# A change to a kernel

A Trainium2 kernel in raw Bass. Each change is traced through the code before it is run; then its result is given, and at the end why.

## The inputs

From the reference program:

~~~python
D_MODEL = 1024
BATCH = 1
SEQ = 512
DEPTH = 2
CHUNK = 64
Q_BLOCK = 128
MLA_HEADS = 8
MLA_NOPE = 64
MLA_ROPE = 32
MLA_V = 64
Q_LORA = 384
KV_LORA = 256
ROPE_THETA = 10000.0
FOX_HEADS = 8
FOX_HEAD_DIM = 64
CONV_CHANNELS = 512
CONV_WIDTH = 31
FFN_HIDDEN = -(-8 * D_MODEL // (3 * 256)) * 256
N_BRANCHES = 3
RMS_EPS = 1e-6
LN_EPS = 1e-5
IN_SIZES = (
    Q_LORA,
    KV_LORA,
    MLA_ROPE,
    FOX_HEADS * FOX_HEAD_DIM,
    FOX_HEADS * FOX_HEAD_DIM,
    FOX_HEADS * FOX_HEAD_DIM,
    FOX_HEADS,
    2 * CONV_CHANNELS,
    N_BRANCHES * D_MODEL,
)
IN_WIDTH = int(sum(IN_SIZES))
IN_SPLITS = [int(v) for v in np.cumsum(IN_SIZES)[:-1]]
kernel_name = "hybrid_mla_fox_conformer_gated"
~~~

The reference program's inputs, by name, type and shape:

~~~text
x: float32 [1, 512, 1024]
positions: int32 [1, 512]
norm_mix_g: float32 [2, 1024]
w_in: float32 [2, 1024, 6312]
b_gate: float32 [2, 3072]
q_norm_g: float32 [2, 384]
w_uq: float32 [2, 384, 768]
kv_norm_g: float32 [2, 256]
w_ukv: float32 [2, 256, 1024]
b_forget: float32 [2, 8]
dw_kernel: float32 [2, 31, 512]
dw_bias: float32 [2, 512]
conv_ln_g: float32 [2, 512]
conv_ln_b: float32 [2, 512]
w_bo_a: float32 [2, 512, 1024]
w_bo_b: float32 [2, 512, 1024]
w_bo_c: float32 [2, 512, 1024]
w_out: float32 [2, 1024, 1024]
norm_ffn_g: float32 [2, 1024]
w_ffn_gate: float32 [2, 1024, 2816]
w_ffn_up: float32 [2, 1024, 2816]
w_ffn_down: float32 [2, 2816, 1024]
final_norm_g: float32 [1024]
~~~

## The kernel

This version passes the check below. Parts that the changes do not touch are left out, as marked.

~~~python
from contextlib import ExitStack, contextmanager
import numpy as np
import concourse.bass as bass
from concourse import mybir
F32 = mybir.dt.float32
F32R = mybir.dt.float32r
BF16 = mybir.dt.bfloat16
I32 = mybir.dt.int32
ALU = mybir.AluOpType
ACT = mybir.ActivationFunctionType
AX_X = mybir.AxisListType.X
P = 128
DEPTH, D, T = 2, 1024, 512
DT = D // P
TT = T // P
Q_LORA, KV_LORA = 384, 256
NOPE, ROPE, VDIM, HEADS = 64, 32, 64, 8
PAIRS = HEADS // 2
CONV, TAPS = 512, 31
CT = CONV // P
FFN = 2816
FT = FFN // P
THETA = 10000.0
RMS_EPS, LN_EPS = 1e-6, 1e-5
MLA_SCALE = (NOPE + ROPE) ** -0.5
FOX_SCALE = NOPE ** -0.5
CHUNK_MASK = 64
MASKED = -1e30
C_Q = 0
C_KV = C_Q + Q_LORA
C_KR = C_KV + KV_LORA
C_QB = C_KR + ROPE
C_KB = C_QB + HEADS * NOPE
C_VB = C_KB + HEADS * NOPE
C_F = C_VB + HEADS * NOPE
C_CONV = C_F + HEADS
C_GATE = C_CONV + 2 * CONV
IN_WIDTH = C_GATE + 3 * D
PARAMS = (("norm_mix_g", 8), ("norm_ffn_g", 8), ("b_gate", 24), ("q_norm_g", 3), ("kv_norm_g", 2), ("dw_bias", 4),
          ("conv_ln_g", 4), ("conv_ln_b", 4))
R_MIX, R_FFN, R_BG, R_Q, R_KV, R_DWB, R_LNG, R_LNB = (sum(n for _, n in PARAMS[:i]) for i in range(8))
ROWS = sum(n for _, n in PARAMS)
G_ROWS = [DEPTH * sum(n for _, n in PARAMS[:i]) + (DT if i else 0) for i in range(8)]
PARAM_ROWS = DEPTH * ROWS + DT
MISC = ROPE + HEADS
CONV_CH, LAT_CH, UP_CH, QKV_CH, MERGE_CH, OUT_CH, FFN_CH, DOWN_CH = 8, 8, 8, 12, 48, 8, 44, 24
CHUNKS = CONV_CH + LAT_CH + UP_CH + QKV_CH + MERGE_CH + OUT_CH + FFN_CH + DOWN_CH
TILES = 8 + 6 + 14 + 12 + 48 + 8 + 44 + 8
EVENTS = 8 + 8 + 15 + 12 + 48 + 8 + 44 + 24
EVACS = TILES - 10
UP_COPIES = 10
BANKS = 4
SCORE_BANKS = 3
STEPS = 2 * HEADS * TT
RAW, SPLIT = 4, 2
DOWN_K = (8, 8, 6)
RAW_CREDIT, EVAC_CREDIT, EXP_CREDIT, TURN_CREDIT, O_CREDIT, STD_CREDIT = RAW, BANKS, SCORE_BANKS, 2, 1, 1
CONV_TAPS = (0, 0, 1, 1, 2, 2, 1, 0)
UP_TAPS = (0, 0, 1, 1, 0, 3, 1, 1)
LN_TURNS = 3
PASS2_TURNS = D // P // 2
CENTRE = ((), (0, 1), (2, 3), ())
SWISH = ((), (0, 1), (2, 3), ())
OC_LOW = ((), (0,), (1, 2), (3,))
FEED = ("v0", "q0", "k0", "v1", "q1", "k1", "v2", "q2", "k2", "v3", "q3", "k3", "g0", "g1", "g2", "g3", "g4", "g5")
FEED_STEPS = (4, 3, 3, 4, 3, 4, 3, 4, 3, 3, 4, 3, 4, 3, 4, 3, 4, 3)
FEED_END = [sum(FEED_STEPS[:n + 1]) - 1 for n in range(len(FEED))]
FEED_UNITS = [u for n in FEED_STEPS for u in {3: (3, 3, 2), 4: (2, 2, 2, 2)}[n]] + [3, 3]
GATES_AHEAD = 3
V_TURN_STEPS = {12: 0, 20: 1, 28: 2, 36: 3}
PASS1 = [(3, c) for c in range(4)] + [(j, c) for j in range(GATES_AHEAD) for c in (2, 3)] + [(j, c) for j in range(4, 8) for c in range(4)]
PASS1_TAPS = [3, 3, 2, 2] + [1] * 5 + [2, 5, 3, 1, 0]
STEP_TAPS = [1 + (g % 3 == 1) for g in range(62)] + [1, 1]
TAP_LIST = [(0, k) for k in range(sum(CONV_TAPS) + sum(UP_TAPS))]
# ... lines 75 to 77 left out
P_AT = (0, P, 3 * P, 6 * P)
FOX_ORDER = ((0, 0, 0), (1, 0, P), (0, 3, 2 * P), (1, 3, 6 * P), (0, 1, 0), (1, 1, 2 * P), (0, 2, 4 * P), (1, 2, 7 * P))
CUM_ROWS = 32 + HEADS
CUM_HI = ROPE
P_T_STEP = 3 * P
P_T_SIZE = 3 * P_T_STEP + T
CHUNK_LIST = (
# ... lines 85 to 95 left out
RING_COUNTS = [16 * sum(c[3] for c in CHUNK_LIST[i::RAW]) for i in range(RAW)]
SQUARES, FEEDS = 5 + CT + 2 * DT, 5 + CT + DT + DT + FT + DT
LAT_AT = {2: (0, 1), 3: (2,), 4: (3, 4)}
LAST = (len(PASS1) + 16 + 8 + FFN // P * 2 + 8) % BANKS
UP_TILES = (1, 1, 2, 2, 2, 2, 0, TT)
UP_EVENTS = (1, 1, 2, 2, 2, 2, 1, TT)
HALVES = [(i + ROPE // 2) % ROPE for i in range(ROPE)]
MISC_AT = [16 * sum(c[3] for c in CHUNK_LIST[i % RAW:i + 1:RAW]) for i in (6, 7)]
LAT, CONVS, UP, QKV, MERGE, MERGE2, OUT, FF, DOWN = 0, 8, 16, 24, 36, 68, 84, 92, 136
X_BLOCKS = 4
WARM = (8, 4)
X_TILES = DT // X_BLOCKS
X_COPIES = (4, 5, 3, 2, 6, 7)
X_EARLY = 2
OWN = 1 + 1 + 4 + 2 + STEPS + DT + 1 + FT
TWO_PI = 2 * np.pi
ROUND = 1.5 * 2.0 ** 23
PI_PARTS = (6.28125, 4058 / 2.0 ** 21, 3.0199160e-7)
PI_DOWN = 3.1415925
def split_views(kind, size, to, of):
    return [(to[:, 0:size], of[:, 0:size])]
def step_of(g):
    pair, s = g // 8, g % 8
    return (pair, s // 4, s % 4, P_AT[s % 4]) if pair < PAIRS else (pair, *FOX_ORDER[s])
def score_slot(g):
    return (g + 2) % SCORE_BANKS
def tile_of(t, j):
    return t[:, bass.ds(j, 1), :].rearrange("p a t -> p (a t)")
class Count:
    def __init__(self, start=0):
        self.n, self.dyn = start, 0
    def add(self, by=1):
        self.n += by
        return self.value
    @property
    def value(self):
        return self.dyn + self.n
@contextmanager
def repeat(eng, times, per):
    with eng.Fori(0, times) as i:
        old = [(c, c.n, c.dyn) for c, _ in per]
        for c, by in per:
            if by:
                c.dyn = c.dyn + i * by
        yield i
        for (c, by), (_, n, _) in zip(per, old):
            assert c.n - n == by, f"a turn adds {c.n - n}, not {by} ({[k for k, (q, _) in enumerate(per) if q is c]})"
        for (c, by), (_, n, dyn) in zip(per, old):
            c.n, c.dyn = n + by * times, dyn
def layers(per):
    for l in range(DEPTH):
        old = [c.n for c, _ in per]
        yield l
        for (c, by), n in zip(per, old):
            assert l == DEPTH - 1 or c.n - n == by, f"a layer adds {c.n - n}, not {by}"
def trunk(nc, dram, out):
    KB = 1024
    base = nc.sbuf_base + (-nc.sbuf_base) % 64
    free = [base]
    def at(name, off, shape, dt=F32):
        return nc.alloc_sbuf_tensor_at(name, shape, dt, offset=off)
    def sb(name, shape, dt=F32):
        size = int(np.prod(shape[1:])) * (2 if dt == BF16 else 4)
        t = at(name, free[0], shape, dt)
        free[0] += size + (-size) % 32
        assert free[0] <= nc.sbuf_usable_end, (name, free[0] - nc.sbuf_usable_end)
        return t
# ... lines 163 to 174 left out
    tmp = [sb(f"tmp{i}", [P, T]) for i in range(4)]
    u_off = free[0]
    u_pad = sb("u_pad", [P, CT, TAPS - 1 + T])
    out_g = [at(f"out_g{i}", u_off + 2 * i * KB, [P, T]) for i in range(4)]
    c_off = free[0]
    c_acc = sb("c_acc", [P, CT, T])
    ones = sb("ones", [P, P])
    ident = sb("ident", [P, P])
    ident_b = sb("ident_b", [P, P], BF16)
    mask_b = sb("mask_b", [P, P], BF16)
    params = sb("params", [P, PARAM_ROWS])
    par = sb("par", [P, ROWS + DT])
    dwk = sb("dwk", [P, CT, DEPTH * TAPS])
    dwk_l = sb("dwk_l", [P, CT, TAPS])
    b_f = sb("b_f", [P, DEPTH])
    exp_sink = sb("exp_sink", [P, 1])
# ... lines 191 to 197 left out
    cum_x = sb("cum_x", [P, T], F32R)
# ... lines 199 to 209 left out
    p_b = at("p_b", r0 + 72 * KB, [P, 10 * P])
# ... lines 211 to 232 left out
    x_diag = x_acc
# ... lines 234 to 249 left out
    x_rows = at("x_rows", r0, [P, TT, D])
    out_rows = at("out_rows", r0, [P, TT, D])
    par_rows = at("par_rows", r0 + 16 * KB, [P, P])
    dw_rows = at("dw_rows", r0 + 17 * KB, [P, CONV])
    const_sb = at("const_sb", r0 + 20 * KB, [P, 3 * P + 2])
# ... lines 255 to 257 left out
    with ExitStack() as ctx:
        bank = [ctx.enter_context(nc.psum_tensor(f"bank{i}", [P, 512], F32)) for i in range(8)]
        s_bank, t_bank, o_bank, stat_bank = bank[0:4], bank[4:6], bank[6], bank[7]
        feed_bank = (stat_bank, s_bank[SCORE_BANKS])
        x_bank = (t_bank[0], t_bank[1], o_bank, stat_bank, s_bank[2], s_bank[3], t_bank[0], t_bank[1])
        def sem(name):
            return ctx.enter_context(nc.semaphore(name))
# ... lines 265 to 290 left out
        cum_zero = sem("cum_zero")
# ... lines 292 to 332 left out
        const_ok = sem("const_ok")
        par_turned = sem("par_turned")
# ... lines 335 to 345 left out
        def passed(eng):
            eng.sem_inc(wait_held, 1)
        block = ctx.enter_context(nc.Block())
        @block.sync
        def _(sp):
            n = [0]
            freed = Count()
            def load(*parts):
                slot = n[0] % RAW
                sp.wait_ge(lo_done, freed.add())
                passed(sp)
                for to, src in parts:
                    sp.dma_start(to(raw[slot]), src).then_inc(raw_ready[slot], 16)
                n[0] += 1
            def block_of(w, row, k_tiles, col):
                src = w[bass.ds(row, k_tiles * P), bass.ds(col, P)].rearrange("(k p) c -> p k c", p=P)
                load((lambda r: r[:, 0:k_tiles * P].rearrange("p (k c) -> p k c", k=k_tiles), src))
            w_in, w_out, w_gate, w_up, w_down = (dram[k] for k in ("w_in", "w_out", "w_ffn_gate", "w_ffn_up", "w_ffn_down"))
            w_bo = [dram[k] for k in ("w_bo_a", "w_bo_b", "w_bo_c")]
            def x_block(i):
                cols = slice(i * X_TILES * P, (i + 1) * X_TILES * P)
                sp.dma_start(x_rows[:, :, cols], dram["x"][:, cols].rearrange("(t p) c -> p t c", p=P)).then_inc(in_x[i], 16)
            for l in layers([(freed, CHUNKS)]):
# ... lines 369 to 376 left out
                if l == 0:
                    for which in (6, 7):
                        (name, rows), at_row = PARAMS[which], G_ROWS[which]
                        sp.dma_start(par_rows[at_row:at_row + DEPTH * rows, :],
                                     dram[name].rearrange("l (r c) -> (l r) c", c=P)).then_inc(in_par, 16)
                    sp.dma_start(par_rows[DEPTH * DT:(DEPTH + 1) * DT, :], dram["final_norm_g"].rearrange("(r c) -> r c", c=P)).then_inc(in_par, 16)
                    sp.dma_start(dw_rows[0:DEPTH * TAPS, :], dram["dw_kernel"]).then_inc(in_dw, 16)
                    sp.dma_start(pos_i[:], dram["positions"].broadcast_to([P, T])).then_inc(in_pos, 16)
                    with nc.allow_non_contiguous_dma("16 biases"):
                        sp.dma_start(b_f[ROPE:MISC, :], dram["b_forget"].rearrange("l h -> h l")).then_inc(in_bf, 16)
# ... lines 387 to 398 left out
                def heads_of(w, row, k_tiles, width, col, cols, b):
                    parts = []
                    for k in range(k_tiles):
                        src = w[bass.ds(row + k * P, P), 4 * b * width:(4 * b + 4) * width].rearrange("p (h c) -> p h c", c=width)
                        to = lambda r, k=k: r[:, 4 * cols * k:4 * cols * (k + 1)].rearrange("p (h c) -> p h c", h=4)
                        parts.append((to, src[:, :, col:col + cols]))
                    load(*parts)
# ... lines 406 to 444 left out
        def _(pool):
# ... lines 446 to 448 left out
            def clear(acc):
                nc.gpsimd.memset(acc[:], 0.0).then_inc(acc_zero, 1)
                pool.wait_ge(acc_zero, zero.add())
            def first_square():
                pool.wait_ge(sq_ready, sq.add())
                pool.sem_inc(sq_added, 1)
                pool.wait_ge(sq_added, sq.value)
            def add_square(acc, ring, i):
                pool.wait_ge(sq_ready, sq.add())
                nc.gpsimd.tensor_tensor(acc[:], acc[:], ring[i % 2][:], ALU.add).then_inc(sq_added, 1)
                pool.wait_ge(sq_added, sq.value)
            def pair_low(pair):
                hi_out, lo_out = (oa_hi, ob_hi)[pair // PAIRS], (oa_lo, ob_lo)[pair // PAIRS]
                pool.wait_ge(o_hi_done, ohi.add())
                nc.gpsimd.tensor_tensor(lo_out[:, pair % PAIRS, :], o_raw[:], hi_out[:, pair % PAIRS, :].bitcast(F32),
                                        ALU.subtract).then_inc(o_lo_done, 1)
                pool.wait_ge(o_lo_done, ol.add())
                passed(pool)
            for s, credit in ((lo_done, RAW_CREDIT), (evac_done, EVAC_CREDIT), (exp_done, EXP_CREDIT),
                              (turn_out, TURN_CREDIT), (o_hi_done, O_CREDIT), (o_lo_done, O_CREDIT), (std_ready, STD_CREDIT),
                              (sq_ready, DT), (sq_added, DT)):
                pool.sem_inc(s, credit)
            nc.gpsimd.memset(ones[:], 1.0).then_inc(zero_ok, 1)
            nc.gpsimd.memset(eps_t[:, 0:1], RMS_EPS).then_inc(zero_ok, 1)
            nc.gpsimd.memset(eps_t[:, 1:2], LN_EPS).then_inc(zero_ok, 1)
            nc.gpsimd.memset(eps_t[:, 2:3], RMS_EPS / MLA_SCALE ** 2).then_inc(zero_ok, 1)
            nc.gpsimd.memset(u_pad[:, :, 0:TAPS - 1], 0.0).then_inc(zero_ok, 1)
            for l in layers([(sq, SQUARES), (zero, 2), (stat, 6), (pv, HEADS),
                                      (evac, EVACS), (fed, FEEDS), (ohi, HEADS), (ol, HEADS), (own, 2), (fz, 1), (rt, 2)]):
# ... lines 478 to 485 left out
                F = slice(ROPE, MISC)
                evac.add(6)
                pool.wait_ge(misc_ready, l + 1)
                passed(pool)
                nc.gpsimd.tensor_scalar(key_a[F, :], misc_t[F, :], b_l[F, :], 0.0, ALU.add, ALU.min).then_inc(forget_m, 1)
                nc.gpsimd.tensor_scalar(misc_t[F, :], misc_t[F, :], b_l[F, :], None, ALU.add).then_inc(pool_own, 1)
                pool.wait_ge(forget_m, fz.add())
                passed(pool)
                nc.gpsimd.tensor_scalar(f_sum[F, :], key_a[F, :], 2.0, None, ALU.mult).then_inc(pool_own, 1)
                pool.wait_ge(pool_own, own.add(2))
                nc.gpsimd.tensor_tensor(f_sum[F, :], f_sum[F, :], misc_t[F, :], ALU.subtract).then_inc(forget_z, 1)
                pool.wait_ge(forget_z, fz.value)
                M = slice(NOPE + ROPE, NOPE + ROPE + TT)
                if l == 0:
                    pool.wait_ge(trig, 2)
                    pool.wait_ge(const_ok, 3)
                nc.gpsimd.memset(q_t[M, :, :], 0.0).then_inc(mask_zero, 1)
                nc.gpsimd.memset(k_t[M, :, :], 0.0).then_inc(mask_zero, 1)
                pool.wait_ge(mask_zero, 2 * (l + 1))
                half = ones[M, 0:CHUNK_MASK].unsqueeze(1).broadcast_to([TT, HEADS, CHUNK_MASK])
                for b in range(TT):
                    mine = ident[M, NOPE + ROPE + b:NOPE + ROPE + b + 1]
                    first, second = b * P, b * P + CHUNK_MASK
                    nc.gpsimd.tensor_scalar(q_t[M, :, first:first + CHUNK_MASK], half, mine, None, ALU.mult).then_inc(mask_put, 1)
                    nc.gpsimd.tensor_scalar(k_t[M, :, second:second + CHUNK_MASK], half, mine, MASKED, ALU.mult, ALU.mult).then_inc(mask_put, 1)
                pool.wait_ge(mask_put, 2 * TT * (l + 1))
                if l == 0:
                    nc.gpsimd.tensor_scalar(cum_x[:], ident[:].unsqueeze(1).broadcast_to([P, TT, P]), 0.0, None, ALU.mult).then_inc(cum_zero, 1)
                    pool.wait_ge(cum_zero, 1)
                    nc.gpsimd.memset(head_col[:], 0.0).then_inc(cum_zero, 1)
                    pool.wait_ge(cum_zero, 2)
                    for n in range(4):
                        first = 32 * n + n // 2
                        nc.gpsimd.tensor_copy(head_col[32 * n:32 * n + HEADS, :],
                                              ident[32 * n:32 * n + HEADS, first:first + HEADS:2]).then_inc(cum_zero, 1)
                        pool.wait_ge(cum_zero, 3 + n)
                evac.add(CONV_CH + 2)
                for g in range(HEADS):
                    if g % 4 == 0:
                        pool.wait_ge(rope_turned, rt.add())
                    rows = slice(ROPE * (g % 4), ROPE * (g % 4 + 1))
# ... lines 527 to 557 left out
        def _(act):
# ... lines 559 to 562 left out
            def split(i):
                size, kind, _, dmas = CHUNK_LIST[i % CHUNKS]
                slot = i % RAW
                act.wait_ge(raw_ready[slot], rr[slot].add(16 * dmas))
                act.wait_ge(mm_done, ev.add(CHUNK_LIST[(i - 2) % CHUNKS][2]))
                last = None
                for to, of in split_views(kind, size, w_hi[i % SPLIT], raw[slot]):
                    last = nc.scalar.copy(to, of)
                last.then_inc(hi_done, 1)
            def feed(src, gain, hi, sq, i, first=False):
                nc.scalar.activation(hi, src, ACT.Copy, scale=gain).then_inc(feed_hi, 1)
                if not first:
                    act.wait_ge(sq_added, sqa.value - 1)
                    passed(act)
                sqa.add()
                nc.scalar.activation(sq[i % 2][:], src, ACT.Square).then_inc(sq_ready, 1)
            def root(std, size, eps, scale=1.0):
                act.wait_ge(stat_done, stat.add())
                nc.scalar.activation(std[:], stat_bank[:], ACT.Sqrt, scale=1.0 / (size * scale ** 2),
                                     bias=eps_t[:, eps:eps + 1]).then_inc(std_ready, 1)
            def row_squares(first, last):
                for t in range(first, last):
                    nc.scalar.activation(row_sq[:, t, :], x_rows[:, t, :], ACT.Square, accum_out=row_sum[:, t:t + 1]).then_inc(row_done, 1)
            def first_root():
                row_squares(2, TT)
                act.wait_ge(row_done, TT)
                nc.scalar.activation(std_col[:], row_sum[:], ACT.Sqrt, scale=1.0 / D, bias=eps_t[:, 0:1]).then_inc(col_std, 1)
            def first_rstd():
                act.wait_ge(stat_done, stat.add())
                nc.scalar.copy(rstd_x[:], stat_bank[:]).then_inc(std_ready, 1)
            def first_tables():
                act.wait_ge(par_turned, 2)
                nc.scalar.copy(params[:, DEPTH * DT:PARAM_ROWS], o_bank[:, DEPTH * DT:PARAM_ROWS])
                nc.scalar.copy(dwk[:], o_bank[:, P:P + CT * DEPTH * TAPS].rearrange("p (c k) -> p c k", c=CT)).then_inc(par_ok, 1)
            def angle_tables():
                act.wait_ge(angles, 2)
                nc.scalar.activation(cos_t[:], tmp[2][:], ACT.Sin).then_inc(trig, 1)
                nc.scalar.activation(sin_t[:], tmp[3][:], ACT.Sin, scale=const_sb[:, 3 * P + 1:3 * P + 2]).then_inc(trig, 1)
            def exp_table():
                nc.scalar.activation(exp_sink[:], eps_t[:, 0:1], ACT.Exp)
            def attention(l):
                F = slice(ROPE, MISC)
                def turn(g):
                    act.wait_ge(turn_done, tn.add())
                    if g % 8 == 0:
                        if g:
                            act.wait_ge(pv_done, pv.value)
                        pv.add()
                    _, e, q, _ = step_of(g)
                    to = p_t[e][:, q * P:q * P + (q + 1) * P_T_STEP].rearrange("p (k c) -> p k c", c=P_T_STEP)[:, :, 0:P]
                    nc.scalar.copy(to, t_bank[g % 2][:, 0:(q + 1) * P].rearrange("p (k q) -> p k q", q=P)).then_inc(turn_out, 1)
                def pair_out(pair):
                    hi_out = (oa_hi, ob_hi)[pair // PAIRS]
                    act.wait_ge(pv_done, ohi.add())
                    act.wait_ge(o_lo_done, olo.value)
                    olo.add()
                    nc.scalar.copy(o_raw[:], o_bank[:])
                    nc.scalar.copy(hi_out[:, pair % PAIRS, :], o_bank[:]).then_inc(o_hi_done, 1)
                for g in range(STEPS):
                    pair, s = g // 8, g % 8
# ... lines 623 to 636 left out
                    if g in (9, 10):
                        e = g - 9
                        act.wait_ge(cum_ready, l + 1)
                        nc.scalar.copy(cum_x[64 * e + CUM_HI:64 * e + CUM_HI + HEADS, :], f_sum[F, :]).then_inc(cum_hi, 1)
                    if g == 13:
                        nc.scalar.copy(head_of[:], head_col[:].unsqueeze(2).broadcast_to([P, PAIRS, P])).then_inc(cum_put, 1)
                    if g == 17:
                        act.wait_ge(cum_low, l + 1)
                        nc.scalar.copy(cum_x[96 - CUM_HI:96 - CUM_HI + HEADS, :], cum_x[32 - CUM_HI:32 - CUM_HI + HEADS, :].bitcast(F32)).then_inc(cum_put, 1)
                    if g - 2 in V_TURN_STEPS:
                        act.wait_ge(vt_done, vt.add())
# ... lines 648 to 663 left out
            def first_split(c):
                act.wait_ge(raw_ready[c], rr[c].add(16))
                nc.scalar.copy(w_hi[c][:], raw[c][:]).then_inc(hi_done, 1)
# ... lines 667 to 796 left out
                def pass2(i, turn=0):
                    for c in range(4):
                        split(MERGE2 + 4 * turn + c + 2)
                        evac.add()
                        e = c // 2
                        if c % 2 == 0:
                            act.wait_ge(evac_done, evac.value)
                            nc.scalar.activation(gate[e][:], tmp[e][:], ACT.Sigmoid,
                                                 bias=par[:, bass.ds(i * 2 + (R_BG + 2 * DT + e), 1)]).then_inc(sig_done, 1)
                        else:
                            act.wait_ge(y_ready, yr.add())
                            nc.scalar.copy(tile_of(y_hi, i * 2 + e), y_sum[e][:]).then_inc(feed_hi, 1)
# ... lines 809 to 817 left out
                def hidden(i, first=False):
                    for c in range(4):
                        split(FF + c + 2)
                        if first and c == 0:
                            root(x_std, D, 0)
                        evac.add()
                        if c % 2 == 0:
                            act.wait_ge(evac_done, evac.value)
                            nc.scalar.activation(tmp[1][:], tmp[0][:], ACT.Sigmoid).then_inc(sig_done, 1)
                        else:
                            act.wait_ge(ff_ready, fr.add())
                            nc.scalar.copy(tile_of(f_hi, i * 2 + c // 2), tmp[2][:]).then_inc(feed_hi, 1)
# ... lines 830 to 853 left out
            act.wait_ge(out_turned, DT)
            act.wait_ge(rstd_ready, 5 * DEPTH + 1)
            for t in range(TT):
                nc.scalar.activation(out_rows[:, t, T:2 * T], bank[TT + t][:], ACT.Copy, scale=rstd_col[:, t:t + 1]).then_inc(out_copied, 1)
        @block.vector
        def _(dve):
# ... lines 860 to 862 left out
            ex.n = EXP_CREDIT
            def mine(ins):
                ins.then_inc(dve_own, 1)
                dve.wait_ge(dve_own, own.add())
            def mine_later(ins):
                ins.then_inc(dve_own, 1)
                own.add()
            def mine_now():
                dve.wait_ge(dve_own, own.value)
            def split(i):
                size, kind = CHUNK_LIST[i % CHUNKS][:2]
                dve.wait_ge(hi_done, hi.add())
                h, last = w_hi[i % SPLIT], None
                for (to, of), (part, _) in zip(split_views(kind, size, w_lo[i % SPLIT], raw[i % RAW]),
                                               split_views(kind, size, h, raw[i % RAW])):
                    last = nc.vector.tensor_tensor(to, of, part.bitcast(F32), ALU.subtract)
                last.then_inc(lo_done, 1)
            def misc_weights(l, part):
                i = LAT + 6 + part
                dve.wait_ge(raw_ready[i % RAW], l * RING_COUNTS[i % RAW] + MISC_AT[part])
                of = raw[i % RAW][:, 0:4 * MISC].rearrange("p (k c) -> p k c", k=4)
                to = misc_w[i % SPLIT][:].rearrange("p (k c) -> p k c", k=4)
                by = params[:, l * DT + 4 * part:l * DT + 4 * part + 4].unsqueeze(2).broadcast_to([P, 4, MISC])
                nc.vector.tensor_tensor(to, of, by, ALU.mult).then_inc(lo_done, 1)
            tiles = [0]
            def tile_ready():
                dve.wait_ge(mm_done, mm.add())
                tiles[0] += 1
                return (tiles[0] - 1) % BANKS
            def evacuated(ins):
                ins.then_inc(evac_done, 1)
                out_n.add()
            def evacuated_here():
                dve.wait_ge(evac_done, out_n.value)
            def scaled(to, b, by, rows=slice(0, P), scale=None):
                if scale is None:
                    return nc.vector.tensor_tensor(to, s_bank[b][rows, :], by[rows, :], ALU.mult)
                return nc.vector.scalar_tensor_tensor(to, s_bank[b][rows, :], scale, by[rows, :], ALU.mult, ALU.mult)
            def feed_low(src, gain, h, lo):
                dve.wait_ge(feed_hi, fh.add())
                if gain is None:
                    ins = nc.vector.tensor_tensor(lo, src, h.bitcast(F32), ALU.subtract)
                else:
                    ins = nc.vector.scalar_tensor_tensor(lo, src, gain, h.bitcast(F32), ALU.mult, ALU.subtract)
                ins.then_inc(feed_lo, 1)
            def factor(root_t, to):
                dve.wait_ge(std_ready, std.add())
                nc.vector.reciprocal(to[:], root_t[:]).then_inc(rstd_ready, 1)
                dve.wait_ge(rstd_ready, rst.add())
                passed(dve)
            def part_of_factor(n, root_t, to):
                if n == 0:
                    dve.wait_ge(std_ready, std.add())
                part = slice(n * P, (n + 1) * P)
                ins = nc.vector.reciprocal(to[:, part], root_t[:, part])
                if n == 3:
                    ins.then_inc(rstd_ready, 1)
                    dve.wait_ge(rstd_ready, rst.add())
            last_tile = [None]
            def tap(c, k):
                if taps.n % (CT * TAPS):
                    dve.wait_ge(tap_done, taps.value - (last_tile[0] not in (None, c)))
                last_tile[0] = c
                if k == 0:
                    ins = nc.vector.tensor_scalar(c_acc[:, c, :], u_pad[:, c, 0:T], dwk_l[:, c, 0:1],
                                                  par[:, R_DWB + c:R_DWB + c + 1], ALU.mult, ALU.add)
                else:
                    ins = nc.vector.scalar_tensor_tensor(c_acc[:, c, :], u_pad[:, c, k:k + T], dwk_l[:, c, k:k + 1],
                                                         c_acc[:, c, :], ALU.mult, ALU.add)
                ins.then_inc(tap_done, 1)
                taps.add()
            def attention():
                def normalise(g):
                    n = g % 4
                    _, _, q, p_at = step_of(g)
                    dve.wait_ge(exp_done, ex.add())
                    mine(nc.vector.reciprocal(row_inv[:, n:n + 1], row_sum[:, n:n + 1]))
                    p = p_b[:, p_at:p_at + (q + 1) * P]
                    nc.vector.tensor_scalar(p, p, row_inv[:, n:n + 1], None, ALU.mult).then_inc(norm_done, 1)
# ... lines 942 to 955 left out
                for g in range(STEPS):
# ... lines 957 to 961 left out
                    nc.vector.tensor_reduce(neg_max[:, n:n + 1], s_bank[score_slot(g)][:, 0:(q + 1) * P], AX_X, ALU.max,
                                            negate=True).then_inc(max_ready, 1)
                    if g and not norm_first:
                        normalise(g - 1)
# ... lines 966 to 972 left out
                        tap(*next(taps_left))
                normalise(STEPS - 1)
                split(QKV + len(FEED) + 1)
                vt.add(4)
                tiles[0] = 0
            dve.wait_ge(in_const, 16)
            nc.vector.tensor_copy(ident[:], const_sb[:, 0:P]).then_inc(const_ok, 1)
            def first_split(i):
                dve.wait_ge(hi_done, hi.add())
                nc.vector.tensor_tensor(w_lo[i][:], raw[i][:], w_hi[i][:].bitcast(F32), ALU.subtract).then_inc(lo_done, 1)
            copied = iter(X_COPIES)
            def copy_x():
                j = next(copied)
                nc.vector.tensor_copy(x_t[:, j, :], x_bank[j][:]).then_inc(x_ready, 1)
            dve.wait_ge(par_ok, 1)
            first_split(0)
# ... lines 989 to 993 left out
            def table_steps():
                steps = Count()
                def step(ins):
                    ins.then_inc(table_step, 1)
                    dve.wait_ge(table_step, steps.add())
                dve.wait_ge(in_pos, 16)
                step(nc.vector.tensor_copy(pos_f[:], pos_i[:]))
                step(nc.vector.tensor_scalar(ang[:], pos_f[:], const_sb[:, 3 * P:3 * P + 1], None, ALU.mult))
                turns = ((0.25, tmp[2], tmp[0]), (0.0, tmp[3], tmp[1]))
                for shift, to, k in turns:
                    ins = nc.vector.tensor_scalar(k[:], ang[:], 1.0 / TWO_PI, shift, ALU.mult, ALU.add)
                step(ins)
                yield
                for by in (ROUND, -ROUND):
                    for shift, to, k in turns:
                        ins = nc.vector.tensor_scalar(k[:], k[:], by, None, ALU.add)
                    step(ins)
                yield
                for part, first in zip(PI_PARTS, (True, False, False)):
                    for shift, to, k in turns:
                        ins = nc.vector.scalar_tensor_tensor(to[:], k[:], -part, (ang if first else to)[:], ALU.mult, ALU.add)
                    step(ins)
                    yield
                step(nc.vector.tensor_scalar(tmp[2][:], tmp[2][:], TWO_PI / 4, None, ALU.add))
                for shift, to, k in turns:
                    nc.vector.tensor_scalar(to[:], to[:], PI_DOWN, -PI_DOWN, ALU.min, ALU.max).then_inc(angles, 1)
                nc.vector.tensor_copy(ident_b[:], const_sb[:, 0:P]).then_inc(const_ok, 1)
                nc.vector.tensor_copy(mask_b[:], const_sb[:, 2 * P:3 * P]).then_inc(const_ok, 1)
                yield
            tables = table_steps()
            def first_factor():
                dve.wait_ge(col_std, 1)
                nc.vector.reciprocal(rstd_col[:], std_col[:]).then_inc(rstd_ready, 1)
                dve.wait_ge(rstd_ready, rst.add())
                nc.vector.tensor_tensor(x_diag[:].rearrange("p (t q) -> p t q", t=TT), ident[:].unsqueeze(1).broadcast_to([P, TT, P]),
                                        rstd_col[:].unsqueeze(2).broadcast_to([P, TT, P]), ALU.mult).then_inc(diag_ready, 1)
                for _ in range(2):
                    copy_x()
                split(LAT + 3)
                dve.wait_ge(std_ready, std.add())
            def layer_params(l):
                for (_, rows), g, r in zip(PARAMS, G_ROWS, (R_MIX, R_FFN, R_BG, R_Q, R_KV, R_DWB, R_LNG, R_LNB)):
                    nc.vector.tensor_copy(par[:, r:r + rows], params[:, bass.ds(l * rows + g, rows)])
                nc.vector.tensor_copy(par[:, ROWS:ROWS + DT], params[:, bass.ds(l * DT + DT, DT)])
                nc.vector.tensor_copy(b_l[ROPE:MISC, :], b_f[ROPE:MISC, bass.ds(l, 1)])
                mine(nc.vector.tensor_copy(dwk_l[:], dwk[:, :, bass.ds(l * TAPS, TAPS)]))
            for l in layers([(hi, CHUNKS - 2), (mm, EVENTS), (out_n, EVACS), (own, OWN), (taps, CT * TAPS), (sg, 4 + 24 + 22),
# ... lines 1041 to 1080 left out
                F = slice(ROPE, MISC)
                for c in range(CONV_CH):
# ... lines 1083 to 1110 left out
                    if c == 6:
                        dve.wait_ge(forget_l, fl.add())
                        dve.wait_ge(forget_m, fl.value)
                        nc.vector.tensor_tensor_scan(f_sum[F, :], tmp[3][F, :], key_a[F, :], 0.0, ALU.add, ALU.subtract).then_inc(cum_ready, 1)
                for c in range(UP_CH):
                    if c == 6:
# ... lines 1117 to 1257 left out
            for t in range(TT):
                nc.vector.tensor_scalar(out_rows[:, t, 0:T], tmp[t][:], rstd_col[:, t:t + 1], None, ALU.mult).then_inc(out_scaled, 1)
        @block.tensor
        def _(pe):
# ... lines 1262 to 1264 left out
            ea = Count()
            def products(bank_t, rows, slot, cols, m, k_tiles, rhs, k0, first, last, fresh, first_x):
                for k in range(k_tiles):
                    if first_x and k in (2, 4):
                        turn_x(k // X_TILES + 1)
                    w = slice(k * cols + m * P, k * cols + m * P + rows)
                    a, b = rhs(k0 + k)
                    if fresh:
                        pe.wait_ge(feed_lo, fl.value + (k0 + k + 1))
                    for p, (wt, x) in enumerate(((w_hi, a), (w_hi, b), (w_lo, a))):
                        ins = nc.tensor.matmul(bank_t[0:rows, :], wt[slot][:, w], x,
                                               start=first and k == 0 and p == 0, stop=last and k == k_tiles - 1 and p == 2)
                return ins
            def chunk(i, rhs, tiles=1, k_tiles=DT, cols=P, k0=0, first=True, last=True, rows=P, fresh=False,
                      bank_free=None, first_x=False):
                pe.wait_ge(lo_done, lo.add())
                for m in range(tiles):
                    if first:
                        if bank_free:
                            bank_free(m)
                        else:
                            pe.wait_ge(evac_done, ev.add())
                        nt[0] += 1
                    products(s_bank[(nt[0] - 1) % BANKS], rows, i % SPLIT, cols, m, k_tiles, rhs, k0, first, last,
                             fresh and m == 0, first_x).then_inc(mm_done, 1)
# ... lines 1290 to 1304 left out
            def statistic(src, n_sq):
                pe.wait_ge(sq_added, sqa.add(n_sq))
                pe.wait_ge(std_ready, std.value)
                nc.tensor.matmul(stat_bank[:], ones[:], src[:], start=True, stop=True).then_inc(stat_done, 1)
                std.add()
            def value_chunk(i, k, bank_free):
# ... lines 1311 to 1324 left out
            def attention(l, rhs):
                fed = ev.value + EVAC_CREDIT
                units = [(n, k) for n in range(len(FEED) + 1) for k in range(DT)]
                def latent_logits(g):
                    _, e, q, _ = step_of(g)
                    head, rows, w = 2 * (g // 8) + e, NOPE + ROPE + TT, (q + 1) * P
                    pe.wait_ge(exp_done, ex.add())
                    nc.tensor.matmul(s_bank[score_slot(g)][:, 0:w], q_t[0:rows, head, q * P:w], k_t[0:rows, head, 0:w],
                                     start=True, stop=True).then_inc(score_done, 1)
                def fox_logits(g):
                    pair, q = g // 8 - PAIRS, step_of(g)[2]
# ... lines 1336 to 1344 left out
                        rows = slice(NOPE * e, NOPE * (e + 1))
                        nc.tensor.matmul(b[e][:, 0:w], q_t[rows, 2 * pair, q * P:w], k_t[rows, 2 * pair, 0:w], start=True, stop=True)
                    for e in range(2):
                        rows = slice(64 * e, 64 * e + CUM_ROWS)
                        nc.tensor.matmul(b[e][:, 0:w], head_of[rows, pair, :], cum_x[rows, 0:w], start=False, stop=True, skip_group_check=True)
                    for e in range(2):
                        nc.tensor.matmul(b[e][:, q * P:w], ident_b[:], mask_b[:], start=False, stop=True,
                                         skip_group_check=True).then_inc(score_done, 1)
                def logits(g):
                    if g < STEPS // 2:
                        latent_logits(g)
                    elif g % 2:
                        fox_logits(g - 1)
# ... lines 1358 to 1375 left out
                def turn(g):
                    _, _, q, p_at = step_of(g)
                    pe.wait_ge(norm_done, nm.add())
                    pe.wait_ge(turn_out, to.value - 1)
                    to.add()
                    for k in range(q + 1):
                        at_k = p_at + k * P
                        ins = nc.tensor.transpose(t_bank[g % 2][:, k * P:(k + 1) * P], p_b[:, at_k:at_k + P], ident[:])
                    ins.then_inc(turn_done, 1)
                def turn_fox_values(v):
                    pe.wait_ge(evac_done, fed + FEED.index(f"v{v}") + 1)
                    pe.wait_ge(o_hi_done, pairs_in.value)
                    vr.add()
                    for t in range(TT):
                        ins = nc.tensor.transpose(o_bank[:, t * P:(t + 1) * P], tmp[v % 2][:, t * P:(t + 1) * P], ident[:])
                    ins.then_inc(vt_done, 1)
                def values(pair, ago):
                    pe.wait_ge(o_hi_done, pairs_in.value)
                    pairs_in.add()
                    pe.wait_ge(v_ready, vr.value)
                    pe.wait_ge(turn_out, to.value - ago)
                    for k in range(TT):
                        for e in range(2):
                            head = 2 * (pair % PAIRS) + e
                            ins = nc.tensor.matmul(o_bank[e * VDIM:(e + 1) * VDIM, k * P:T], v_n[:, k, head * VDIM:(head + 1) * VDIM],
                                                   p_t[e][:, k * (P_T_STEP + P):k * P_T_STEP + T], start=(k == 0), stop=True,
                                                   skip_group_check=True)
                    ins.then_inc(pv_done, 1)
                pe.wait_ge(const_ok, 3)
                pe.wait_ge(evac_done, ev.value + EVAC_CREDIT)
                pe.wait_ge(evac_act, ea.value - 1)
                pe.wait_ge(rope_put, rp.add(HEADS))
                pe.wait_ge(kr_put, krp.add(4))
                pe.wait_ge(mask_put, 2 * TT * (l + 1))
                logits(0)
# ... lines 1411 to 1427 left out
            def turn_x(i):
                pe.wait_ge(in_x[i], 16)
                for j in range(i * X_TILES, (i + 1) * X_TILES):
                    if j >= 6:
                        pe.wait_ge(x_early, j - 5)
                    for t in range(TT):
                        ins = nc.tensor.transpose(x_bank[j][:, t * P:(t + 1) * P], x_rows[:, t, j * P:(j + 1) * P], ident[:])
                    ins.then_inc(x_turned, 1)
            def turn_params():
                pe.wait_ge(in_par, 16 * len(PARAMS))
                pe.wait_ge(x_ready, 4)
                nc.tensor.transpose(o_bank[:, 0:PARAM_ROWS], par_rows[0:PARAM_ROWS, :], ident[0:PARAM_ROWS, 0:PARAM_ROWS])
                pe.wait_ge(in_dw, 16)
                R = DEPTH * TAPS
                for c in range(CT):
                    ins = nc.tensor.transpose(o_bank[:, P + c * R:P + (c + 1) * R], dw_rows[0:R, c * P:(c + 1) * P], ident[0:R, 0:R])
                ins.then_inc(par_turned, 1)
            def warm(times):
                for _ in range(times):
                    nc.tensor.matmul(s_bank[1][:, 0:P], ones[:], ones[:], start=True, stop=True)
            pe.wait_ge(zero_ok, 1)
            warm(WARM[0])
            pe.wait_ge(const_ok, 1)
            pe.wait_ge(in_mix, 16)
            nc.tensor.transpose(s_bank[0][:, 0:DEPTH * DT], par_rows[0:DEPTH * DT, :], ident[0:DEPTH * DT, 0:DEPTH * DT]).then_inc(par_turned, 1)
            warm(WARM[1])
            turn_x(0)
            turn_x(1)
            pe.wait_ge(par_ok, 1)
            for l in layers([(lo, CHUNKS), (ev, EVACS), (ea, UP_COPIES), (fl, FEEDS), (sqa, SQUARES), (std, 5), (ex, STEPS),
                                    (nm, STEPS), (to, STEPS), (pairs_in, HEADS), (vr, PAIRS), (rp, HEADS), (krp, 4)]):
# ... lines 1459 to 1463 left out
                else:
# ... lines 1465 to 1468 left out
                    pe.wait_ge(x_ready, 3)
                    nc.tensor.matmul(stat_bank[:], ones[:], x_diag[:], start=True, stop=True).then_inc(stat_done, 1)
                    std.add()
                chunk(LAT + 2, h, k_tiles=4, last=False)
# ... lines 1473 to 1486 left out
                def dense_put(n):
                    pe.wait_ge(evac_done, ev.value + n)
                def copied(n):
                    pe.wait_ge(evac_act, ea.value + n)
# ... lines 1491 to 1503 left out
                for m, (j, c) in enumerate(PASS1):
# ... lines 1505 to 1512 left out
                    if (turn, c) == (0, 0):
                        pe.wait_ge(c_summed, (CT - 1) * (l + 1))
                        nc.tensor.matmul(stat_bank[:], ones[:], c_sum[:], start=True, stop=True).then_inc(stat_done, 1)
                    if (turn, c) == (1, 0):
                        statistic(ln_acc, CT)
# ... lines 1518 to 1527 left out
                fl.add(DT)
                def hidden(first=False):
                    for c in range(4):
                        chunk(FF + c, h, fresh=(first and c == 0))
                        if first and c == 0:
                            fl.add(DT)
                            statistic(x_acc, DT)
# ... lines 1535 to 1538 left out
                def turn_out_tile(j):
                    pe.wait_ge(out_tile, j + 1)
                    if j == 0:
                        pe.wait_ge(std_ready, std.value)
                    if j == 4:
                        pe.wait_ge(out_copied, TT)
                    for t in range(TT):
                        ins = nc.tensor.transpose(bank[TT + t][:, j % 4 * P:(j % 4 + 1) * P], out_g[j % 4][:, t * P:(t + 1) * P], ident[:])
                    ins.then_inc(out_turned, 1)
                for i in range(2):
                    for c in range(12):
                        b = c % 3
                        chunk(DOWN + c, f, k_tiles=DOWN_K[b], k0=8 * b, first=(b == 0), last=(b == 2), fresh=(i == 0 and c < 3))
                        j = i * 4 + c // 3
# ... lines 1553 to 1557 left out
            for t in range(TT):
                nc.tensor.matmul(s_bank[LAST][:, t:t + 1], x_acc[:, t * P:(t + 1) * P], ones[:, 0:1], start=(t == 0), stop=True,
                                 skip_group_check=True)
            pe.wait_ge(sq_ready, DEPTH * SQUARES + DT)
            for t in range(TT):
                ins = nc.tensor.matmul(s_bank[LAST][:, t:t + 1], x_sq[(DT - 1) % 2][:, t * P:(t + 1) * P], ones[:, 0:1], start=False, stop=True,
# ... lines 1564 to 1567 left out
def kernel(**inputs):
# ... lines 1569 to 1592 left out
    for name, a in arrays.items():
        dram[name[3:]] = nc.dram_tensor(name, a.shape, mybir.dt.from_np(a.dtype), kind="ExternalInput").ap()
    out = nc.dram_tensor("out_x", (T, D), F32, kind="ExternalOutput").ap()
# ... lines 1596 to 1599 left out
~~~

## The check

Each version is built for the chip and then run in the instruction-level simulator with its race detector on. The run must end, and the outputs must be finite and agree with the reference within bounds. A version can fail by a data race, a semaphore race, a deadlock, NaN or inf, wrong values, a read of memory that it has not written, or a refusal by the build. The simulator fills memory that was never written with NaN and refuses most reads of bytes that still belong to an earlier tile. The race detector takes semaphore waits and drains, with what follows from them, as order. Queue order serves between TensorE's matmuls and transposes, except in the row-tile case below; on another engine it does not order a compute instruction's write after an earlier compute instruction's read, whatever the distance. It also counts as data races, when nothing orders them, two engines on one PSUM bank and 32-partition quadrant, reads included; two matmuls from different row tiles of one tiling mode into one bank and quadrant; and two Pool instructions in which different Q7 cores both read or both write the same 16 partitions, the cores being counted from each operand's start partition. A wait on an engine's compute instruction covers its earlier compute instructions. Most reads of SBUF or PSUM bytes last written under another tensor's name are refused, padding included.

## Change 1, to the kernel above

~~~diff
--- before.py
+++ after.py
@@ -179,9 +179,10 @@
     c_off = free[0]
     c_acc = sb("c_acc", [P, CT, T])
     ones = sb("ones", [P, P])
+    ident_off = free[0]
     ident = sb("ident", [P, P])
-    ident_b = sb("ident_b", [P, P], BF16)
-    mask_b = sb("mask_b", [P, P], BF16)
+    ident_r = at("ident_r", ident_off, [P, P], F32R)
+    mask_r = sb("mask_r", [P, P], F32R)
     params = sb("params", [P, PARAM_ROWS])
     par = sb("par", [P, ROWS + DT])
     dwk = sb("dwk", [P, CT, DEPTH * TAPS])
@@ -498,7 +499,7 @@
                 M = slice(NOPE + ROPE, NOPE + ROPE + TT)
                 if l == 0:
                     pool.wait_ge(trig, 2)
-                    pool.wait_ge(const_ok, 3)
+                    pool.wait_ge(const_ok, 2)
                 nc.gpsimd.memset(q_t[M, :, :], 0.0).then_inc(mask_zero, 1)
                 nc.gpsimd.memset(k_t[M, :, :], 0.0).then_inc(mask_zero, 1)
                 pool.wait_ge(mask_zero, 2 * (l + 1))
@@ -976,7 +977,7 @@
                 vt.add(4)
                 tiles[0] = 0
             dve.wait_ge(in_const, 16)
-            nc.vector.tensor_copy(ident[:], const_sb[:, 0:P]).then_inc(const_ok, 1)
+            nc.vector.tensor_copy(ident_r[:], const_sb[:, 0:P]).then_inc(const_ok, 1)
             def first_split(i):
                 dve.wait_ge(hi_done, hi.add())
                 nc.vector.tensor_tensor(w_lo[i][:], raw[i][:], w_hi[i][:].bitcast(F32), ALU.subtract).then_inc(lo_done, 1)
@@ -1017,8 +1018,7 @@
                 step(nc.vector.tensor_scalar(tmp[2][:], tmp[2][:], TWO_PI / 4, None, ALU.add))
                 for shift, to, k in turns:
                     nc.vector.tensor_scalar(to[:], to[:], PI_DOWN, -PI_DOWN, ALU.min, ALU.max).then_inc(angles, 1)
-                nc.vector.tensor_copy(ident_b[:], const_sb[:, 0:P]).then_inc(const_ok, 1)
-                nc.vector.tensor_copy(mask_b[:], const_sb[:, 2 * P:3 * P]).then_inc(const_ok, 1)
+                nc.vector.tensor_copy(mask_r[:], const_sb[:, 2 * P:3 * P]).then_inc(const_ok, 1)
                 yield
             tables = table_steps()
             def first_factor():
@@ -1348,7 +1348,7 @@
                         rows = slice(64 * e, 64 * e + CUM_ROWS)
                         nc.tensor.matmul(b[e][:, 0:w], head_of[rows, pair, :], cum_x[rows, 0:w], start=False, stop=True, skip_group_check=True)
                     for e in range(2):
-                        nc.tensor.matmul(b[e][:, q * P:w], ident_b[:], mask_b[:], start=False, stop=True,
+                        nc.tensor.matmul(b[e][:, q * P:w], ident_r[:], mask_r[:], start=False, stop=True,
                                          skip_group_check=True).then_inc(score_done, 1)
                 def logits(g):
                     if g < STEPS // 2:
@@ -1401,7 +1401,7 @@
                                                    p_t[e][:, k * (P_T_STEP + P):k * P_T_STEP + T], start=(k == 0), stop=True,
                                                    skip_group_check=True)
                     ins.then_inc(pv_done, 1)
-                pe.wait_ge(const_ok, 3)
+                pe.wait_ge(const_ok, 2)
                 pe.wait_ge(evac_done, ev.value + EVAC_CREDIT)
                 pe.wait_ge(evac_act, ea.value - 1)
                 pe.wait_ge(rope_put, rp.add(HEADS))
~~~

### Trace

1. The hunks in order.
 - Allocation: `ident_off = free[0]` is taken before `ident = sb("ident", [P, P])`. `ident_r = at("ident_r", ident_off, [P, P], F32R)` is placed on the same offset. `ident_b` and `mask_b` (BF16) go, and `mask_r` (F32R) comes.
 - Pool: `pool.wait_ge(const_ok, 3)` becomes 2.
 - Vector, first copy: the destination changes from `ident[:]` to `ident_r[:]`, and it still increments `const_ok`.
 - Vector, table steps: the copies to `ident_b` and `mask_b` become one copy to `mask_r`.
 - Tensor, fox_logits: the operands become `ident_r[:]` and `mask_r[:]`, into `b[e][:, q * P:w]`.
 - Tensor, attention: `pe.wait_ge(const_ok, 3)` becomes 2.

2. Space. `sb` takes 128 x 4 = 512 bytes per partition for `ident`. The removed pair took 128 x 2 = 256 bytes each, 512 together. `mask_r` takes 128 x 4 = 512 bytes, since only BF16 counts two bytes. `ident_r` is made by `at` and does not move `free[0]`. Growth is 0 bytes, so every later offset, `params` onwards, stays where it was.

3. The count on `const_ok`. Increments before the change were `ident`, `ident_b` and `mask_b`, three in all. After it there are two: the `ident_r` copy, and the `mask_r` copy in the last stage of `table_steps`. Both waits that asked for 3 now ask for 2. The first transpose on the tensor queue keeps `pe.wait_ge(const_ok, 1)`. Could 1 be reached by `mask_r` first? Both copies are on the Vector queue, with the `ident_r` copy issued ahead of everything there. The `mask_r` copy follows the waits on `table_step`, which cover earlier Vector instructions, so the values come in the fixed order 1, 2. No wait is left above the reachable count, and a hang from this semaphore is excluded.

4. Operand rules for the new matmul. `ident_r` is the stationary operand of 128 columns and `mask_r[:]` the moving one of 128 columns. The output `b[e][:, q * P:w]` has w = (q + 1) * P, so it is 128 columns for q = 0 as for q = 3, within a bank. Both operands are F32R, so the dtypes match each other. The neighbour above it reads `cum_x[rows, 0:w]`, also allocated as F32R, and accumulates into the same banks. The two operands are produced by Vector copies whose destination is F32R, as `cum_x` is produced by copies into an F32R tensor. The Trainium skill does not say that such an operand has any further rule at this width. The lines of fox_logits that pick `b` are left out, but they are not altered. Values: ones and zeros pass exactly, and the mask is copied from `const_sb[:, 2 * P:3 * P]`; its numbers are built in left-out lines of `kernel`. It was held at BF16 before, so F32R cannot be the coarser form of it.

5. Order on `mask_r`. The reader is fox_logits, after `pe.wait_ge(const_ok, 2)` at the head of attention. The writer increments `const_ok` to 2. The read is therefore ordered after the write. In layer 1 nothing writes it again in the printed lines.

6. Who writes `ident` now? Its only printed writer was `nc.vector.tensor_copy(ident[:], const_sb[:, 0:P])`, and this line has become `nc.vector.tensor_copy(ident_r[:], const_sb[:, 0:P])`. `ident` and `ident_r` are separate tensors made by separate allocation calls: one through `sb("ident", ...)`, the other through `at("ident_r", ...)`. They share bytes, not a name.

7. Which readers still say `ident`? On the tensor queue, first:
 `nc.tensor.transpose(s_bank[0][:, 0:DEPTH * DT], par_rows[0:DEPTH * DT, :], ident[0:DEPTH * DT, 0:DEPTH * DT])`, with DEPTH * DT = 16, so `ident[0:16, 0:16]`.
 Then `turn_x(0)` and `turn_x(1)` use `ident[:]`, `turn_params` uses `ident[0:PARAM_ROWS, 0:PARAM_ROWS]` and `ident[0:R, 0:R]` with R = 62, and `turn(g)` and `turn_fox_values` use `ident[:]`. On Pool, `mine = ident[M, NOPE + ROPE + b:...]`, the `cum_x` clearing and `head_col` read it. On Vector, `first_factor` reads `ident[:].unsqueeze(1)`. None of these was changed by the diff, and none goes through `ident_r[:].bitcast(F32)`.

8. Is that a mere alias which the simulator lets through? By the check, most reads of bytes last written under another tensor's name are refused. At the first transpose, the 64 bytes on each of partitions 0 to 15 were last written by the `ident_r` copy. The name of the read is `ident`. The wait `const_ok >= 1` orders the two perfectly, so this is no race; the order makes certain that the ownership is `ident_r`'s at the moment of the read.

9. Does the rest of the kernel suggest that the name may be ignored? Where the code wants an F32 view of an F32R tensor, it writes `w_hi[i][:].bitcast(F32)`, `h.bitcast(F32)` or `cum_x[...].bitcast(F32)`, which stays within one tensor. Where it overlays buffers, as `out_g` over `u_off`, the printed readers take `out_g`'s own name; those writers are in left-out lines and settle nothing here. So no printed line shows a cross-name read being accepted.

10. Could another failure come earlier? Before the first transpose the tensor queue has `warm(WARM[0])`, which reads `ones` after `zero_ok`, and that is unchanged. The Vector queue's first instruction reads `const_sb` after `in_const` reaches 16, likewise unchanged. At the build, the names `ident_b` and `mask_b` no longer appear in any printed line; left-out lines cannot be checked for them. The overlapping allocation itself goes through `at`, the same call that places `out_g` inside `u_pad`.

11. Weighing. The count on `const_ok`, the space, the operand shapes and the order on `mask_r` all hold. What does not hold is the ownership of the identity's bytes: they are written once, as `ident_r`, and read everywhere as `ident`. The very first transpose, that of the `norm_mix_g` rows, meets this on every schedule, long before fox_logits uses the new operands. A refusal by the build of the F32R matmul is possible but has no printed line behind it. The forecast is a refused read of bytes belonging to another tensor.

Verdict before the run: it reads memory that it has not written, or goes out of bounds (chance of passing: 9 in 100).

### Result

The version read memory that it had not written, or went out of bounds.

~~~text
RuntimeError: Attempt to read data for sbuf tensor ident_76 (id: 33) accessed memory that's potentially conflicting with
  - ident_r_77 (line 156, 
~~~

## Trying a fix

Step 8 found it, on the writer named in step 6: the message's `ident_76` (id 33) is the name that reads, and `ident_r_77` the name that last wrote the bytes. The text breaks off after "line 156,". One allocation with an F32 view supplies one owner for every reader.

~~~diff
--- before.py
+++ after.py
@@ -180,7 +180,6 @@
     c_acc = sb("c_acc", [P, CT, T])
     ones = sb("ones", [P, P])
-    ident_off = free[0]
-    ident = sb("ident", [P, P])
-    ident_r = at("ident_r", ident_off, [P, P], F32R)
+    ident_r = sb("ident_r", [P, P], F32R)
+    ident = ident_r[:].bitcast(F32)
     mask_r = sb("mask_r", [P, P], F32R)
     params = sb("params", [P, PARAM_ROWS])
~~~

`ident` becomes an F32 view of `ident_r`, so the copy, the transposes and the Pool and Vector reads use one tensor. It still takes 512 bytes per partition, and `const_ok` still reaches 2. The new risk is slicing a view after `bitcast`, including the step of 2 for `head_col`; the printed code slices other views. The F32R mask matmul had not run yet and may hide a second fault. Passing is likely. Chance of passing: 85 in 100.

The patched version passed the check.

The patch removes what the check refused: one tensor owns the identity's bytes, and the run accepts an F32 view of it being sliced, as well as the F32R mask matmul that the forecast still doubted. It gives up no order and no part of the change. By the printed lines the addresses, element widths, instructions and waits are those of the failing version; only the name under which `ident` is read differs, so the patch quiets the check and does not alter what a chip would do. The patched version was not run on a chip. Another place to mend was each reader of `ident`, which could read a slice of `ident_r` with its own `.bitcast(F32)`.

## Why change 1 failed

The rule comes from the check: most reads of bytes last written under another tensor's name are refused, however well they are ordered. Before the change, `nc.vector.tensor_copy(ident[:], const_sb[:, 0:P])` wrote under the name that was read, and that protected these lines.

By the code, a chip would likely not be harmed: the address is the same, elements are four bytes wide under both names, and `const_ok` orders the first transpose's read after the write. The failing version was not run on one.

The trace in hindsight. Steps 6 to 8 decided it: the sole printed writer renamed, the readers not, and the name rule applied to an ordered read. The message confirms this cause, though not that the first transpose is the reader.

Step 7's list is not complete: `turn_out_tile` also transposes with `ident[:]`. Step 11 is false in "read everywhere as `ident`": the fox matmul reads `ident_r[:]`. Step 4 is false in "as `cum_x` is produced by copies": its first write is Pool's `tensor_scalar` multiply by 0.0, and copies follow. Its sentence on what the Trainium skill "does not say" is no support for the matmul.

Step 4's view of the mask numbers rested on left-out lines of `kernel`, and step 10's search for leftover names on printed lines alone. The patched version's pass settles, for the simulator, the doubt about the F32R matmul and the `const_ok` count of 2.

To carry over. When two tensor names cover the same bytes, compare the name that each reader uses with the name of the last write to those bytes: under this check a read under another name is refused, even when it is ordered after the write.
